# A change to a kernel

A Trainium2 kernel in Tile. Each change is traced through the code before it is run; then its result is given, and at the end why.

## The reference

~~~python
import numpy as np
def setup_inputs():
    batch, n_heads, seq_len, head_dim = 4, 8, 1024, 64
    return {
        "q": np.random.randn(batch, n_heads, seq_len, head_dim).astype(np.float32) * 0.1,
        "k": np.random.randn(batch, n_heads, seq_len, head_dim).astype(np.float32) * 0.1,
        "v": np.random.randn(batch, n_heads, seq_len, head_dim).astype(np.float32) * 0.1,
        "bias": np.random.randn(1, 1, seq_len, seq_len).astype(np.float32) * 0.1,
    }
def reference(q: np.ndarray, k: np.ndarray, v: np.ndarray, bias: np.ndarray) -> np.ndarray:
    head_dim = q.shape[-1]
    scale = 1.0 / np.sqrt(head_dim)
    scores = scale * np.matmul(q, k.transpose(0, 1, 3, 2))
    scores = scores + bias
    scores_max = np.max(scores, axis=-1, keepdims=True)
    attn = np.exp(scores - scores_max) / (np.sum(np.exp(scores - scores_max), axis=-1, keepdims=True) + 1e-8)
    return np.matmul(attn, v).astype(np.float32)
import numpy as _np_drawn
_drawn = setup_inputs
def setup_inputs():
    _np_drawn.random.seed(101306910)
    return _drawn()
~~~

## The kernel

This version passes the check below.

~~~python
from contextlib import ExitStack
import concourse.bass as bass
import concourse.tile as tile
from concourse import mybir
from concourse.masks import make_identity
from concourse._compat import with_exitstack
F32 = mybir.dt.float32
BF = mybir.dt.bfloat16
ACTF = mybir.ActivationFunctionType
ALU = mybir.AluOpType
I32, U16 = mybir.dt.int32, mybir.dt.uint16
@with_exitstack
def kernel_body(
    ctx: ExitStack,
    tc: tile.TileContext,
    q: bass.AP,
    k: bass.AP,
    v: bass.AP,
    bias: bass.AP,
    out: bass.AP,
):
    nc = tc.nc
    B, H, S, D = q.shape
    P = 128
    NCH = S // P
    D1 = D + 1
    NP = B * H // 2
    scale = 1.0 / (D ** 0.5)
    qf = q.rearrange("b (g t) (p c) d -> (b g) p t (c d)", t=2, p=P)
    kf = k.rearrange("b (g t) (p c) d -> (b g) p t (c d)", t=2, p=P)
    vf = v.rearrange("b (g t) (p c) d -> (b g) p t c d", t=2, p=P)
    of = out.rearrange("b h (p c) d -> p (b h) c d", p=P)
    bf_ = bias.rearrange("a b (p c) k -> p (a b c) k", p=P)
    GROUPS = (4, 6, 6)
    RING = 9
    NE = 9
    C0 = 3
    consts = ctx.enter_context(tc.tile_pool(name="consts", bufs=1))
    land = ctx.enter_context(tc.tile_pool(name="land", bufs=3))
    vland = ctx.enter_context(tc.tile_pool(name="vland", bufs=2))
    raw = ctx.enter_context(tc.tile_pool(name="raw", bufs=2))
    kq = ctx.enter_context(tc.tile_pool(name="kq", bufs=RING))
    ep = ctx.enter_context(tc.tile_pool(name="ep", bufs=NE))
    op = ctx.enter_context(tc.tile_pool(name="op", bufs=2))
    dp = ctx.enter_context(tc.tile_pool(name="dp", bufs=2))
    dy = ctx.enter_context(tc.tile_pool(name="dy", bufs=3))
    de = ctx.enter_context(tc.tile_pool(name="de", bufs=2))
    small = ctx.enter_context(tc.tile_pool(name="small", bufs=4))
    ps_s = ctx.enter_context(tc.tile_pool(name="ps_s", bufs=1, space=bass.MemoryType.PSUM))
    ps_x = ctx.enter_context(tc.tile_pool(name="ps_x", bufs=1, space=bass.MemoryType.PSUM))
    ident = consts.tile([P, P], BF)
    ident8 = consts.tile([P, P], BF)
    warm = consts.tile([P, 1], F32)
    sgn = consts.tile([P, 1], F32)
    qs = consts.tile([P, NCH, P], BF)
    qz = [consts.tile([P, NCH, P], BF, name=f"qz{x}") for x in range(2)]
    zeros = consts.tile([P, 512], BF)
    braw = consts.tile([P, NCH, S], BF)
    vall = consts.tile([P, 2 * NP, NCH, D1], BF)
    b0f = dp.tile([P, S], F32, name="df")
    q0f = dy.tile([P, S], I32, name="dy").bitcast(F32)[:, :2 * C0 * D].rearrange("p (t c d) -> p t c d", t=2, d=D)
    q0r = consts.tile([P, 2, NCH - C0, D], BF)
    k0f = dp.tile([P, S], F32, name="dt").rearrange("p (t c d) -> p t c d", t=2, d=D)
    places = [ps_s.tile([P, 2, 512], F32, name=f"pl{x}") for x in range(3)]
    slots = []
    batches = []
    first_pair, split_pair, group_of = set(), set(), {}
    pr0 = 0
    for g, n in enumerate(GROUPS):
        heads = list(range(2 * pr0, 2 * (pr0 + n)))
        rounds = []
        a = (len(heads) * 2 // 3 + 1) // 2 * 2
        tail = [(2, c, h, h == heads[a]) for c in (3, 4) for h in heads[a:]]
        assert len(tail) <= a
        middle = [[(0, 3, h, h == heads[0]), (1, 4, h, h == heads[0])] + tail[i:i + 1] for i, h in enumerate(heads[:a])]
        ends = [[[(x, c + x, h, h == heads[0] and (go or g == 0)) for x in range(3)] for h in heads]
                for go, c in enumerate((5, 0) if g % 2 else (0, 5))]
        rounds = ends[0] + middle + ends[1]
        first_pair.add(pr0)
        group_of[pr0] = g
        split_pair.add(heads[a] // 2)
        for i in range(0, len(rounds), 2):
            b = []
            for r in rounds[i:i + 2]:
                b += range(len(slots), len(slots) + len(r))
                slots += r
            batches.append(b)
        pr0 += n
    last = [s for s in batches[-1] if s >= len(slots) - len(rounds[-1])]
    batches[-1] = batches[-1][:-len(last)]
    batches.append(last)
    NS, NB = len(slots), len(batches)
    batch_of = {s: b for b, ss in enumerate(batches) for s in ss}
    assert sorted(x[1:3] for x in slots) == sorted((c, h) for c in range(NCH) for h in range(2 * NP))
    first_slot = {}
    last_slot = {}
    for s, x in enumerate(slots):
        first_slot.setdefault(x[2] // 2, s)
        last_slot[x[2] // 2] = s
    before = {}
    at_place = {}
    for s, x in enumerate(slots):
        before[s] = at_place.get(x[0])
        at_place[x[0]] = s
    dslots = set()
    may_d = [x[0] == 2 and 24 < s < NS - 18 and not any(y[3] for y in slots[s:s + 4]) for s, x in enumerate(slots)]
    raws, lands, arrs = {}, {}, {}
    def load_k(pr):
        lands[pr, 1] = t = land.tile([P, 2, NCH, D], BF, name="k16")
        nc.gpsimd.dma_start(out=t.rearrange("p t c d -> p t (c d)"), in_=kf[pr])
    def load_q(pr, cs):
        if pr == 0:
            lands[0, 0] = q0r
        elif (pr, 0) not in lands:
            lands[pr, 0] = land.tile([P, 2, NCH, D], BF, name="q16")
        to = lands[pr, 0] if pr == 0 else lands[pr, 0][:, :, cs, :]
        nc.gpsimd.dma_start(out=to.rearrange("p t c d -> p t (c d)"),
                            in_=qf[pr][:, :, cs.start * D:cs.stop * D])
    def side_by_side(pr, x, cs):
        n = cs.stop - cs.start
        raws[pr, x, cs.start] = t = raw.tile([P, NCH, 2, D], BF, name="qk"[x] + "r")
        nc.vector.tensor_copy(t[:, :n].rearrange("p c t d -> p t c d"), lands[pr, x][:] if pr == 0 else lands[pr, x][:, :, cs, :])
    def load_v(pr):
        if pr < GROUPS[0]:
            lands[pr, "v"] = vland.tile([P, 2, NCH, D], BF, name="v16")
            nc.gpsimd.dma_start(out=lands[pr, "v"].rearrange("p t c d -> p t (c d)"),
                                in_=vf[pr].rearrange("p t c d -> p t (c d)"))
            return
        for t in range(2):
            nc.gpsimd.dma_start(out=vall[:, 2 * pr + t, :, :D], in_=vf[pr, :, t])
    def arrays(pr):
        if pr not in arrs:
            t = {x: kq.tile([P, NCH, P], BF, name=x) for x in (("ko", "ke", "qo", "qe") if pr else ("ko", "qo"))}
            if pr in split_pair:
                t["qs"] = qs
            if pr in first_pair:
                t["qz"] = qz[group_of[pr] % 2]
            arrs[pr] = t
        return arrs[pr]
    def linked(pr):
        return pr + 1 < NP
    def transposes(pr, which, c0, n, tag, px=None, at=0, to=None):
        if px is None:
            px = ps_x.tile([P, n, P], BF, tag=tag, name="px")
        for c in range(at, to or n):
            nc.tensor.transpose(px[:, c, :], raws[pr, which, c0][:, c].rearrange("p t d -> p (t d)"), ident[:])
        return px
    def copy_out(pr, which, c0, n, px):
        t = arrays(pr)
        cs = slice(c0, c0 + n)
        if which:
            nc.vector.tensor_copy(t["ko"][:, cs, :], px[:])
        else:
            nc.vector.tensor_scalar(t["qo"][:, cs, :], px[:], sgn[:], None, op0=ALU.mult)
    def double(pr, which, c0, n, part, w):
        t = arrays(pr)
        cs = slice(c0, c0 + n)
        rows = slice(D, P) if part == 1 else slice(0, D)
        to = arrays(pr + 1) if part == 1 else t
        if which:
            w.tensor_copy(to["ke"][rows, cs, :], t["ko"][rows, cs, :])
        else:
            w.tensor_scalar(to[("qe", "qe", "qs", "qz")[part]][rows, cs, :], t["qo"][rows, cs, :], -1.0, 1.0,
                            op0=ALU.mult, op1=ALU.mult)
    def parts(pr, which):
        return ([0] if pr else []) + ([1] if linked(pr) else []) + (
            [] if which else [2] * (pr in split_pair) + [3] * (pr in first_pair))
    def operands(s):
        x, c, h, start = slots[s]
        pr = h // 2
        t = arrs[pr]
        if start:
            return t["ko"], t["qz"] if pr in first_pair else t["qs"]
        return (t["ko"], t["qo"]) if h % 2 else (t["ke"], t["qe"])
    def fill_half(s, b, what):
        x, c, h, start = slots[s]
        kk, qq = operands(s)
        for i in range(4):
            kc = 4 * b + i
            to = places[x][:, b, i * P:(i + 1) * P]
            if what == "b":
                nc.tensor.matmul(to, braw[:, c, :].rearrange("p (kp kc) -> p kc kp", kc=NCH)[:, kc, :], ident8[:],
                                 start=i == 0, stop=False, skip_group_check=True)
            else:
                nc.tensor.matmul(to, kk[:, kc, :], qq[:, c, :], start=False, stop=True, skip_group_check=True)
    def fill(s):
        for what in "bs" if slots[s][3] else "s":
            for b in range(2):
                fill_half(s, b, what)
    etile = {}
    def exp(s):
        etile[s] = ep.tile([P, NCH, P], BF, name="E")
        e = etile[s].rearrange("p (b c) q -> p b (c q)", b=2)
        n = 1 if s == 0 else 2
        for i in range(0, 2, n):
            nc.scalar.activation(e[:, i:i + n].rearrange("p b x -> p (b x)"),
                                 places[slots[s][0]][:, i:i + n].rearrange("p b x -> p (b x)"), ACTF.Exp, scale=scale)
    G, Q, V = 2.1636577, 0.079166021, 8.3923227
    LOG2E = 1.4426950408889634
    N = NCH * P
    def d_steps(s):
        t = {}
        w = nc.vector
        def fixed():
            t["y"] = dy.tile([P, N], I32, name="dy")
            t["lo"] = t["y"].bitcast(U16).rearrange("p (q w) -> p q w", w=2)[:, :, 0]
            w.tensor_scalar(t["y"][:], places[slots[s][0]].rearrange("p b x -> p (b x)"), scale * LOG2E * 65536.0,
                            127.0 * 65536.0, op0=ALU.mult, op1=ALU.add)
        def frac():
            t["f"] = dp.tile([P, N], F32, name="df")
            w.tensor_scalar(t["f"][:], t["lo"], G / 65536.0, None, op0=ALU.mult)
        def roots():
            t["t"] = dp.tile([P, N], F32, name="dt")
            w.scalar_tensor_tensor(t["t"][:], t["f"][:], -G, t["f"][:], op0=ALU.add, op1=ALU.mult)
        def rest():
            w.scalar_tensor_tensor(t["f"][:], t["t"][:], Q, t["f"][:], op0=ALU.mult, op1=ALU.add)
        def curve():
            w.scalar_tensor_tensor(t["t"][:], t["f"][:], V, t["t"][:], op0=ALU.add, op1=ALU.mult)
        def last():
            etile[s] = de.tile([P, NCH, P], BF, name="de")
            w.scalar_tensor_tensor(etile[s].bitcast(U16).rearrange("p c q -> p (c q)"), t["y"][:], 1.0 / 512.0, t["t"][:],
                                   op0=ALU.mult, op1=ALU.add)
        return [(1140, fixed), (605, frac), (1135, roots), (1135, rest), (1135, curve), (1135, last)]
    bank = {}
    def av(s, b, tag):
        if b not in bank:
            bank[b] = [ps_x.tile([P, 7, D1], F32, tag=tag, name="po"), []]
        po, units = bank[b]
        j = len(units)
        units.append(s)
        h = slots[s][2]
        for kc in range(NCH):
            nc.tensor.matmul(po[:, j, :], etile[s][:, kc, :], vall[:, h, kc, :], start=j == 0 and kc == 0,
                             stop=kc == NCH - 1, skip_group_check=True)
    def evac(b):
        po, units = bank[b]
        n = len(units)
        rs = small.tile([P, 7, 1], F32, name="rs")
        nc.vector.reciprocal(rs[:, :n, :], po[:, :n, D:D1])
        ob = op.tile([P, 7, D], F32, name="ob")
        nc.vector.tensor_tensor(ob[:, :n, :], po[:, :n, :D], rs[:, :n, :].to_broadcast([P, n, D]), op=ALU.mult)
        stores = []
        j = 0
        while j < n:
            x, c, h, start = slots[units[j]]
            i = j + 1
            while i < n and slots[units[i]][1:3] == (c + i - j, h):
                i += 1
            stores.append((of[:, h, c:c + i - j, :], ob[:, j:i, :]))
            j = i
        return stores
    with tc.manual_schedule():
        half = NCH // 2
        nc.sync.dma_start(out=q0f[:], in_=qf[0][:, :, :C0 * D].rearrange("p t (c d) -> p t c d", d=D))
        nc.scalar.dma_start(out=b0f[:], in_=bf_[:, 0, :])
        for i in range(2):
            nc.sync.dma_start(out=k0f[:, :, i * half:(i + 1) * half].rearrange("p t c d -> p t (c d)"),
                              in_=kf[0][:, :, i * half * D:(i + 1) * half * D])
        nc.vector.memset(zeros[:], 0.0)
        nc.vector.memset(warm[:], 0.0)
        nc.vector.memset(sgn[:D, :], -1.0)
        nc.vector.memset(sgn[D:, :], 1.0)
        nc.scalar.activation(warm[:], warm[:], ACTF.Exp)
        make_identity(nc, ident[:])
        nc.gpsimd.memset(qz[0][D:, :, :], 0.0)
        nc.gpsimd.memset(qs[D:, :, :], 0.0)
        first, rest = slice(0, C0), slice(C0, NCH)
        for c in (1, 2):
            nc.gpsimd.dma_start(out=braw[:, c, :], in_=bf_[:, c, :])
        load_k(1)
        load_q(1, first)
        load_v(0)
        load_k(2)
        load_q(2, first)
        load_v(1)
        load_k(3)
        load_q(3, first)
        nc.gpsimd.dma_start(out=braw[:, 3, :], in_=bf_[:, 3, :])
        for i in range(10):
            nc.tensor.matmul(places[2][:, 0, :], zeros[:, :P], zeros[:], start=True, stop=True)
        qr0 = raws[0, 0, 0] = consts.tile([P, C0, 2, D], BF, name="qr0")
        kr0 = [raw.tile([P, NCH, 2, D], BF, name="kr") for i in range(2)]
        raws[0, 1, 0], raws[0, 1, half] = kr0
        t0 = arrays(0)
        nc.vector.memset(vall[:, :, :, D:D1], 1.0)
        nc.vector.memset(qz[1][D:, :, :], 0.0)
        nc.vector.tensor_scalar(ident8[:], ident[:], 1.0 / scale, None, op0=ALU.mult)
        nc.vector.tensor_copy(qr0.rearrange("p c t d -> p t c d"), q0f[:])
        nc.vector.tensor_copy(kr0[0][:, :half].rearrange("p c t d -> p t c d"), k0f[:, :, :half])
        nc.scalar.copy(braw[:, 0, :], b0f[:])
        nc.scalar.copy(kr0[1][:, :half].rearrange("p c t d -> p t c d"), k0f[:, :, half:])
        pq = transposes(0, 0, 0, C0, "xa")
        pk = transposes(0, 1, 0, half, "xb")
        nc.vector.tensor_scalar(t0["qz"][:D, :C0, :], pq[:D], 1.0, None, op0=ALU.mult)
        copy_out(0, 1, 0, half, pk)
        copy_out(0, 0, 0, C0, pq)
        for i in range(2):
            fill_half(0, i, "b")
        fill_half(0, 0, "s")
        copy_out(0, 1, half, half, transposes(0, 1, half, half, "xb"))
        fill_half(0, 1, "s")
        double(0, 1, 0, NCH, 1, nc.vector)
        double(0, 0, 0, C0, 1, nc.vector)
        load_q(0, rest)
        load_v(2)
        load_q(3, rest)
        nc.gpsimd.dma_start(out=braw[:, 4, :], in_=bf_[:, 4, :])
        load_q(1, rest)
        load_q(2, rest)
        load_v(3)
        for c in range(5, NCH):
            nc.gpsimd.dma_start(out=braw[:, c, :], in_=bf_[:, c, :])
        FILL, AV = 450, 265
        L_PE, L_ACT, L_DVE = 205, 210, 140
        EXP = 906
        ISSUE, COPY = 70, 4000
        T0 = 7400.0
        bias_at = {0: T0, 1: 8300, 2: 9700, 3: 20800, 4: 25600, 5: 30500, 6: 32000, 7: 33500}
        land_at = {(1, 1, 0): 11300, (1, 0, 0): 12100, (2, 1, 0): 15200, (2, 0, 0): 15800, (3, 1, 0): 18700,
                   (3, 0, 0): 19300, (0, 0, C0): 21700, (3, 0, C0): 24200, (1, 0, C0): 26600, (2, 0, C0): 27600}
        v_at, vland_at = {}, {0: 13600, 1: 17200, 2: 23200, 3: 29200}
        t_dma = 33500
        t_pe, t_act, t_dve, t_pool = T0, T0, T0, T0 + 20000
        filled, used = {0: T0 + L_PE}, {}
        av_done = {}
        e_at = {}
        x_free = {"xa": T0, "xb": T0}
        ready = {("ko", 0): T0, ("qo", 0, 0): T0, ("qz", 0, 0): T0, ("qe1", 1, 0): T0 + 800, ("ke1", 1): T0 + 800}
        raw_at = {}
        q_items = [(p, 0, 0, C0) for p in range(1, GROUPS[0])] + [(p, 0, C0, NCH - C0) for p in (0, 3, 1, 2)]
        q_items += [(p, 0, 0, NCH) for p in range(GROUPS[0], NP)]
        k_items = [(p, 1, 0, NCH) for p in range(1, NP)]
        n1 = GROUPS[0] - 1
        pieces = [y for x in zip(k_items[:n1], q_items[:n1]) for y in x] + q_items[n1:n1 + GROUPS[0]]
        pieces += [y for x in zip(k_items[n1:], q_items[n1 + GROUPS[0]:]) for y in x]
        need_at = {}
        for p, which, c0, n in pieces:
            need_at[p, which, c0] = min(s for s, x in enumerate(slots) if x[2] // 2 == p and (c0 == 0 or x[1] >= c0))
        queue = {x: [s for s, y in enumerate(slots) if y[0] == x] for x in range(3)}
        queue[0].pop(0)
        next_fill, next_act = 1, 0
        avq = list(range(NS))
        acts = [0]
        dav = []
        dve_q = []
        b_tag = {}
        half_done = []
        waiting, free_lands, loads = [], set(), list(range(GROUPS[0], NP))
        sp_q, t_sp = [], T0
        AHEAD = 60
        DEP = 115
        ROOM = 5000
        MARGIN = 250
        WINDOW = 4
        def part(pr, c):
            return C0 if pr < GROUPS[0] and c >= C0 else 0
        def keys(s):
            x, c, h, start = slots[s]
            pr = h // 2
            if start:
                return [("ko", pr), ("qz" if pr in first_pair else "qs", pr, part(pr, c))]
            if h % 2:
                return [("ko", pr), ("qo", pr, part(pr, c))]
            return [("ke", pr), ("ke1", pr), ("qe", pr, part(pr, c)), ("qe1", pr, part(pr - 1, c))]
        def arrange(pr, which, c0, n):
            if (pr, which, c0) not in land_at:
                waiting.append((pr, which, c0, n))
                return
            urgent = need_at[pr, which, c0] - next_fill < 12
            cost = 90 + 40 * n
            def run(t2):
                side_by_side(pr, which, slice(c0, c0 + n))
                raw_at[pr, which, c0] = t2 + cost + L_DVE
                if which == 0 and c0 + n == NCH:
                    free_lands.add(pr)
                    while loads and loads[0] - 3 in free_lands:
                        load(loads.pop(0), t2)
            dve_q.append((land_at[pr, which, c0], 0 if urgent else 2, cost, run))
        def load(pr, t):
            load_k(pr)
            load_q(pr, slice(0, NCH))
            land_at[pr, 1, 0] = dma(pool(t, 750), 1800)
            land_at[pr, 0, 0] = dma(pool(t, 750), 1800)
            for p in [pr - 1] * (pr > GROUPS[0]) + [pr] * (pr + 1 == NP):
                load_v(p)
                v_at[p] = dma(pool(0, 1900), 4800)
            for x in [x for x in waiting if x[0] == pr]:
                waiting.remove(x)
                arrange(*x)
        def move_v(pr):
            def run(t2):
                nc.vector.tensor_copy(vall[:, 2 * pr:2 * pr + 2, :, :D], lands[pr, "v"][:])
                v_at[pr] = t2 + 340 + L_DVE
            dve_q.append((vland_at[pr], 0.3, 340, run))
        def dma(at, cost):
            nonlocal t_dma
            t_dma = max(t_dma, at) + cost
            return t_dma + 2500
        def doubles(pr, which, c0, n, t2, urgent):
            for x in parts(pr, which):
                key = (("ke", "ke1")[x], pr + (x == 1)) if which else (("qe", "qe1", "qs", "qz")[x], pr + (x == 1), c0)
                if which and pr >= GROUPS[0]:
                    sp_q.append((t2 + L_DVE, lambda t3, x=x, key=key: copy_k(pr, x, key, t3)))
                elif which or urgent:
                    cost = 90 + 38 * n
                    def run(t3, x=x, key=key, cost=cost):
                        double(pr, which, c0, n, x, nc.vector)
                        ready[key] = t3 + cost + L_DVE
                    dve_q.append((t2, 0.2 if urgent else 2, cost, run))
                else:
                    double(pr, which, c0, n, x, nc.gpsimd)
                    pool(t2)
                    ready[key] = pool(0, 125 * n + 100) + 300
        def copy_k(pr, x, key, t):
            rows = slice(D, P) if x else slice(0, D)
            nc.sync.dma_start(out=arrays(pr + x)["ke"][rows], in_=arrs[pr]["ko"][rows])
            ready[key] = t + COPY
        def get(key):
            return ready.get(key)
        def act_free(s=None):
            t = t_act
            for j in range(next_act, len(acts)):
                t = max(t, filled[acts[j]]) + EXP
                if acts[j] == s:
                    break
            return t
        def fill_ready(s):
            p = before[s]
            t = 0.0
            if p is not None:
                if p in used:
                    t = used[p]
                elif p in filled and p not in dslots:
                    t = act_free(p) + L_ACT
                else:
                    return None
            for key in keys(s):
                if get(key) is None:
                    return None
                t = max(t, get(key))
            if slots[s][3]:
                if slots[s][1] not in bias_at:
                    return None
                t = max(t, bias_at[slots[s][1]])
            return t
        def pe_cands():
            out = []
            for x in range(3):
                if not queue[x] or queue[x][0] > next_fill + WINDOW:
                    continue
                s = queue[x][0]
                r = fill_ready(s)
                if r is not None and (before[s] is None or before[s] in used):
                    cost = FILL * (2 if slots[s][3] else 1)
                    def do(t, s=s, x=x, cost=cost):
                        nonlocal next_fill
                        fill(s)
                        filled[s] = t + cost + L_PE
                        queue[x].pop(0)
                        next_fill = min([y[0] for y in queue.values() if y], default=NS)
                        if may_d[s] and backlog(t) < ROOM:
                            dslots.add(s)
                            avq.remove(s)
                            start_d(s)
                        else:
                            acts.append(s)
                    out.append((max(t_pe, r), cost, do, 0, s))
            if avq:
                s = avq[0]
                b = batch_of[s]
                if s in e_at and slots[s][2] // 2 in v_at:
                    r = max(e_at[s], v_at[slots[s][2] // 2])
                    tag = b_tag.get(b)
                    if tag is None:
                        f, tag = min((x_free[y], y) for y in x_free)
                        r = max(r, f)
                    if r < 1e11:
                        def do(t, s=s, b=b, tag=tag):
                            b_tag[b] = tag
                            x_free[tag] = 1e12
                            av(s, b, tag)
                            avq.pop(0)
                            av_done[s] = t + AV
                            rest = [y for y in avq if batch_of[y] == b]
                            if not rest:
                                while dav and dav[0][0] <= t + AV + 300 and len(bank[b][1]) < 7:
                                    y = dav.pop(0)[1]
                                    av(y, b, tag)
                                    t += AV
                                close(b, tag, t + AV + L_PE)
                        out.append((max(t_pe, r), AV, do, 1, 0))
            elif dav:
                r, s = dav[0]
                f, tag = min((x_free[y], y) for y in x_free)
                r = max(r, f)
                if r < 1e11:
                    def do(t, s=s, tag=tag):
                        dav.pop(0)
                        x_free[tag] = 1e12
                        av(s, NB + s, tag)
                        close(NB + s, tag, t + AV + L_PE)
                    out.append((max(t_pe, r), AV, do, 1, 0))
            if pieces:
                pr, which, c0, n = pieces[0]
                need = need_at[pr, which, c0]
                ring = pr + 1 - RING
                lag = len([s for s in avq[:NE] if s in e_at])
                if ((pr, which, c0) in raw_at and next_fill >= need - AHEAD and (ring < 0 or last_slot[ring] < next_fill)
                        and (lag < 6 or need - next_fill < 8 or half_done)):
                    f, tag = half_done[0] if half_done else min((x_free[y], y) for y in x_free)
                    r = max(f, raw_at[pr, which, c0])
                    to = n if half_done else (n + 1) // 2
                    cost = (n // 2 if half_done else to) * 56
                    urgent = need - next_fill < 12
                    if r < 1e11:
                        def begin(t, pr=pr, which=which, c0=c0, n=n, tag=tag, to=to):
                            px = transposes(pr, which, c0, n, tag, to=to)
                            x_free[tag] = 1e12
                            half_done[:] = [(t, tag), px, to]
                        def end(t, pr=pr, which=which, c0=c0, n=n, tag=tag, cost=cost):
                            pieces.pop(0)
                            px = transposes(pr, which, c0, n, tag, px=half_done[1], at=half_done[2])
                            half_done.clear()
                            items = k_items if which else q_items
                            i = items.index((pr, which, c0, n)) + 2
                            if i < len(items):
                                arrange(*items[i])
                            def run(t2):
                                copy_out(pr, which, c0, n, px)
                                done = t2 + 60 * n + 150
                                x_free[tag] = done + L_DVE
                                if which:
                                    ready["ko", pr] = done + L_DVE
                                else:
                                    ready["qo", pr, c0] = done + L_DVE
                                doubles(pr, which, c0, n, done, urgent)
                            dve_q.append((t + cost + L_PE, 0 if urgent else 2, 60 * n + 150, run))
                        out.append((max(t_pe, r), cost, end if half_done else begin, 2 if next_fill < need - 9 else 0.5, 0))
            return out
        def pool(at, cost=0):
            nonlocal t_pool
            t_pool = max(t_pool, at) + cost
            return t_pool
        def close(b, tag, t):
            units = bank[b][1]
            cost = 230 + 120 + 67 * len(units)
            def run(t2):
                for to, of_ in evac(b):
                    sp_q.append((t2 + cost + L_DVE, lambda t3, to=to, of_=of_: nc.sync.dma_start(out=to, in_=of_)))
                x_free[tag] = t2 + cost + L_DVE
            dve_q.append((t, 1, cost, run))
        chains, d_wait = [], []
        def backlog(t):
            x = max(0, t_dve - t) + sum(y[2] for y in dve_q if y[0] < t + 3000 and y[1] < 3)
            return x + sum(sum(y[0] for y in c) for c in chains) / 2 + sum(sum(y[0] for y in c[1:]) for r, s, c in d_wait) / 2
        def start_d(s):
            steps = d_steps(s)
            def first(t):
                steps[0][1]()
                used[s] = t + steps[0][0] + L_DVE
                d_wait.append((t + steps[0][0] + DEP, s, steps))
                next_chain(t)
            dve_q.append((filled[s], 0.5, steps[0][0], first))
        def next_chain(t):
            if d_wait and len(chains) < 2:
                r, s, steps = d_wait.pop(0)
                chains.append(steps[1:])
                step(s, chains[-1], max(r, t))
        def step(s, left, t):
            cost = left[0][0]
            def run(t2):
                left.pop(0)[1]()
                if left:
                    step(s, left, t2 + cost + DEP)
                    return
                dav.append((t2 + cost + L_DVE, s))
                chains[:] = [x for x in chains if x is not left]
                next_chain(t2 + cost)
            dve_q.append((t, 3, cost, run))
        def pe_pick():
            c = pe_cands()
            if not c:
                return None
            fills = [x for x in c if x[3] == 0]
            others = [x for x in c if x[3] != 0]
            now = [x for x in fills if x[0] <= t_pe]
            if now:
                return min(now, key=lambda x: x[4])
            limit = 1e12
            r = [y for y in (fill_ready(z[0]) for z in queue.values() if z and z[0] <= next_fill + WINDOW) if y is not None]
            if r:
                limit = max(min(r), act_free() - FILL - L_PE - MARGIN)
            ok = [x for x in others if x[0] + x[1] <= limit]
            return min(ok + fills, key=lambda x: (x[0], x[3])) if ok + fills else None
        def dve_pick():
            if not dve_q:
                return None
            best = min(dve_q, key=lambda x: (max(x[0], t_dve), x[1]))
            start = max(best[0], t_dve)
            if best[1] >= 3:
                soon = [x for x in dve_q if x[1] < 3 and x[0] < start + 350]
                if soon:
                    best = min(soon, key=lambda x: (x[0], x[1]))
            return best
        for pr in range(GROUPS[0]):
            move_v(pr)
        for x in k_items[:2] + q_items[:2]:
            arrange(*x)
        while next_fill < NS or next_act < len(acts) or avq or dav or dve_q or sp_q:
            c = []
            if next_act < len(acts):
                s = acts[next_act]
                if next_act < NE or acts[next_act - NE] in av_done:
                    r = max(t_act, filled[s], av_done[acts[next_act - NE]] if next_act >= NE else 0)
                    c.append((r, 0))
            d = dve_pick()
            if d:
                c.append((max(t_dve, d[0]), 1))
            p = pe_pick()
            if p:
                c.append((p[0], 2))
            if sp_q:
                o = min(sp_q, key=lambda x: x[0])
                c.append((max(t_sp, o[0]), 3))
            if not c:
                p = min(pe_cands(), key=lambda x: x[0])
                c.append((p[0], 2))
            t, who = min(c)
            if who == 0:
                s = acts[next_act]
                exp(s)
                t_act = t + EXP
                next_act += 1
                used[s] = e_at[s] = t_act + L_ACT
            elif who == 1:
                dve_q.remove(d)
                t_dve = t + d[2]
                d[3](t)
            elif who == 3:
                sp_q.remove(o)
                t_sp = t + ISSUE
                o[1](t)
            else:
                t_pe = t + p[1]
                p[2](t)
_INS = ['q', 'k', 'v', 'bias']
_OUTS = [((4, 8, 1024, 64), 'float32')]
def kernel(**inputs):
    import numpy as _np
    import concourse.bacc as _bacc
    import concourse.tile as _tile
    from concourse import mybir as _mybir
    from concourse.bass_utils import run_bass_kernel_spmd as _run
    nc = _bacc.Bacc("TRN2", target_bir_lowering=False, num_devices=1)
    arrays, args = {}, []
    for name in _INS:
        a = _np.ascontiguousarray(inputs[name])
        if a.dtype.kind in "iu":
            a = a.astype(_np.int64)
        arrays[f"in_{name}_dram"] = a
        args.append(nc.dram_tensor(f"in_{name}_dram", a.shape, _mybir.dt.from_np(a.dtype), kind="ExternalInput").ap())
    for i, (shape, dtype) in enumerate(_OUTS):
        dt = _mybir.dt.from_np(_np.dtype(dtype))
        args.append(nc.dram_tensor(f"out_{i}_dram", shape, dt, kind="ExternalOutput").ap())
    with _tile.TileContext(nc) as tc:
        kernel_body(tc, *args)
    r = _run(nc, [arrays], core_ids=[0])
    got = tuple(r.results[0][f"out_{i}_dram"] for i in range(len(_OUTS)))
    return got[0]
~~~

## The check

Each version is built for the chip and then run in the instruction-level simulator with its race detector on. The run must end, and the outputs must be finite and agree with the reference within bounds. A version can fail by a data race, a semaphore race, a deadlock, NaN or inf, wrong values, a read of memory that it has not written, or a refusal by the build. The simulator fills memory that was never written with NaN and refuses most reads of bytes that still belong to an earlier tile. Tile gives a tile its slot at its first write; tiles of one tag take their slots in the order in which the code first writes them, while other ready work may be reordered; a deadlock over slots is found when the kernel is built.

## Change 1, to the kernel above

~~~diff
--- before.py
+++ after.py
@@ -33,6 +33,7 @@
     bf_ = bias.rearrange("a b (p c) k -> p (a b c) k", p=P)
     GROUPS = (4, 6, 6)
     RING = 9
+    TURNED = 10
     NE = 9
     C0 = 3
     consts = ctx.enter_context(tc.tile_pool(name="consts", bufs=1))
@@ -137,6 +138,22 @@
                 t["qz"] = qz[group_of[pr] % 2]
             arrs[pr] = t
         return arrs[pr]
+    HALF = 205
+    def layout_steps(pr, which):
+        l = lands[pr, which]
+        t = {}
+        def new(x):
+            raws[pr, which, x] = t[x] = raw.tile([P, NCH, 2, D], BF, name="qk"[which] + "r")
+            return t[x]
+        if which:
+            return [(410, lambda: nc.vector.tensor_copy(new(0).rearrange("p c t d -> p t c d"), l[:]))]
+        minus = lambda to, of: nc.vector.tensor_scalar(to, of, -1.0, None, op0=ALU.mult)
+        return [(HALF, lambda: minus(new(0)[:, :, 0, :], l[:, 0])),
+                (HALF, lambda: nc.vector.tensor_copy(t[0][:, :, 1, :], l[:, 1])),
+                (HALF, lambda: nc.vector.tensor_copy(new(1)[:, :, 0, :], l[:, 0])),
+                (HALF, lambda: minus(t[1][:, :, 1, :], lands[pr - 1, 0][:, 1]))]
+    def turn(to, of):
+        nc.sync.dma_start_transpose(to[:], of.rearrange("p c t d -> p c (t d)"))
     def linked(pr):
         return pr + 1 < NP
     def transposes(pr, which, c0, n, tag, px=None, at=0, to=None):
@@ -163,7 +180,7 @@
             w.tensor_scalar(to[("qe", "qe", "qs", "qz")[part]][rows, cs, :], t["qo"][rows, cs, :], -1.0, 1.0,
                             op0=ALU.mult, op1=ALU.mult)
     def parts(pr, which):
-        return ([0] if pr else []) + ([1] if linked(pr) else []) + (
+        return ([0] if pr else []) + ([1] if linked(pr) and (which or pr + 1 < TURNED) else []) + (
             [] if which else [2] * (pr in split_pair) + [3] * (pr in first_pair))
     def operands(s):
         x, c, h, start = slots[s]
@@ -328,8 +345,8 @@
         ready = {("ko", 0): T0, ("qo", 0, 0): T0, ("qz", 0, 0): T0, ("qe1", 1, 0): T0 + 800, ("ke1", 1): T0 + 800}
         raw_at = {}
         q_items = [(p, 0, 0, C0) for p in range(1, GROUPS[0])] + [(p, 0, C0, NCH - C0) for p in (0, 3, 1, 2)]
-        q_items += [(p, 0, 0, NCH) for p in range(GROUPS[0], NP)]
-        k_items = [(p, 1, 0, NCH) for p in range(1, NP)]
+        q_items += [(p, 0, 0, NCH) for p in range(GROUPS[0], TURNED)]
+        k_items = [(p, 1, 0, NCH) for p in range(1, TURNED)]
         n1 = GROUPS[0] - 1
         pieces = [y for x in zip(k_items[:n1], q_items[:n1]) for y in x] + q_items[n1:n1 + GROUPS[0]]
         pieces += [y for x in zip(k_items[n1:], q_items[n1 + GROUPS[0]:]) for y in x]
@@ -347,6 +364,7 @@
         half_done = []
         waiting, free_lands, loads = [], set(), list(range(GROUPS[0], NP))
         sp_q, t_sp = [], T0
+        turns, turned, t_turn = [(p, x) for p in range(TURNED, NP) for x in (1, 0)], {}, T0
         AHEAD = 60
         DEP = 115
         ROOM = 5000
@@ -371,7 +389,7 @@
             def run(t2):
                 side_by_side(pr, which, slice(c0, c0 + n))
                 raw_at[pr, which, c0] = t2 + cost + L_DVE
-                if which == 0 and c0 + n == NCH:
+                if which == 0 and c0 + n == NCH and pr + 1 < TURNED:
                     free_lands.add(pr)
                     while loads and loads[0] - 3 in free_lands:
                         load(loads.pop(0), t2)
@@ -387,6 +405,51 @@
             for x in [x for x in waiting if x[0] == pr]:
                 waiting.remove(x)
                 arrange(*x)
+        def advance():
+            while turns:
+                pr, which = turns[0]
+                ring = pr + 1 - RING
+                if ((pr, which, 0) not in land_at or next_fill < first_slot[pr] - AHEAD or last_slot[ring] >= next_fill
+                        or any(y[1] == which for y in pieces) or pr > TURNED and (pr - 1, which) not in turned
+                        or which == 0 and pr in split_pair and any(
+                            x[3] and x[2] // 2 in split_pair and x[2] // 2 < pr for x in slots[next_fill:])):
+                    return
+                turns.pop(0)
+                prio = 0 if first_slot[pr] - next_fill < 12 else 2
+                steps = layout_steps(pr, which)
+                left = list(steps)
+                def run(t, pr=pr, which=which, left=left, prio=prio):
+                    cost, step = left.pop(0)
+                    step()
+                    if left:
+                        dve_q.append((t + cost, prio, cost, run))
+                        return
+                    if which == 0:
+                        free_lands.add(pr - 1)
+                        while loads and loads[0] - 3 in free_lands:
+                            load(loads.pop(0), t)
+                    sp_q.append((t + cost + L_DVE, lambda t2: turn_k(pr, t2) if which else turn_q(pr, t2)))
+                dve_q.append((max(land_at[pr, which, 0], turned.get((pr - 1, which), 0)), prio, steps[0][0], run))
+        def turning(to, of, t):
+            nonlocal t_turn, t_sp
+            turn(to, of)
+            t_sp += 1230
+            t_turn = max(t_turn, t) + 2700
+            return t_turn + 2200
+        def turn_k(pr, t):
+            done = turned[pr, 1] = ready["ko", pr] = turning(arrays(pr)["ko"], raws[pr, 1, 0], t)
+            for x in (0, 1)[:NP - pr]:
+                sp_q.append((done, lambda t2, x=x: copy_k(pr, x, (("ke", "ke1")[x], pr + x), t2)))
+        def turn_q(pr, t):
+            a = arrays(pr)
+            ready["qo", pr, 0] = turning(a["qo"], raws[pr, 0, 0], t)
+            done = turned[pr, 0] = ready["qe", pr, 0] = ready["qe1", pr, 0] = turning(a["qe"], raws[pr, 0, 1], t)
+            for x in ("qs", "qz"):
+                if x in a:
+                    def copy(t2, x=x):
+                        nc.sync.dma_start(out=a[x][:D], in_=a["qe"][:D])
+                        ready[x, pr, 0] = t2 + COPY
+                    sp_q.append((done, copy))
         def move_v(pr):
             def run(t2):
                 nc.vector.tensor_copy(vall[:, 2 * pr:2 * pr + 2, :, :D], lands[pr, "v"][:])
@@ -607,6 +670,7 @@
         for x in k_items[:2] + q_items[:2]:
             arrange(*x)
         while next_fill < NS or next_act < len(acts) or avq or dav or dve_q or sp_q:
+            advance()
             c = []
             if next_act < len(acts):
                 s = acts[next_act]
~~~

### Trace

1. Hunks in order.
 (a) `TURNED = 10`, a constant.
 (b) `HALF`, `layout_steps`, `turn`: DVE writes tiles of tags `qr`/`kr` (pool `raw`, bufs=2); an SP transposing DMA reads them.
 (c) `parts` drops part 1 of q when `pr + 1 >= TURNED`.
 (d) `q_items`/`k_items` end at pair 9.
 (e) `turns`, `turned`, `t_turn`.
 (f) `arrange` no longer frees pair 9's land.
 (g) `advance`, `turning`, `turn_k`, `turn_q` write `ko`, `qo`, `qe`, `ke`, `qs`, `qz`.
 (h) `advance()` at each trip of the loop.

2. Are the signs right? The old `qo` is `sgn` times the transpose: rows 0-63 hold -q_even, rows 64-127 +q_odd. The new `new(0)` has `minus` on `l[:, 0]` and a copy of `l[:, 1]`; t is the outer half of the (t d) axis, so the transposed rows agree. The old `qe` is +q_even of pr above and -q_odd of pr-1 below. `new(1)` copies `l[:, 0]` and takes `minus` of `lands[pr - 1, 0][:, 1]`. Negating bf16 is exact, so the cancelling sums in `places` still cancel as before. Layouts agree.

3. Is the transpose legal and of the right shape? `to` is [128, 8, 128] bf16, the source [128, 8, 128] bf16. Swapping the outer and inner axes gives out[(t d), c, p], which is `transposes` for each c. The Trainium skill asks for HWDGE, an SBUF destination, a 2-byte dtype and a partition count divisible by 16; `nc.sync`, SBUF, BF and 128 meet that, and it describes SBUF-to-SBUF transposes. How the builder reads a three-dimensional source is not in the printed lines.

4. Can transposes collide? The Trainium skill's DMA page warns of silent corruption by two transposing streams. Every `turn` goes through `nc.sync`, and no other transposing DMA appears; the skill says that ordinary DMAs beside a transpose need nothing. One stream only.

5. Who writes each operand of pair 10? `ko`: `turn_k`. `ke` upper rows: `copy_k(10, 0)`. `ke` lower rows: pair 9's `doubles`, whose k branch keeps part 1 through `linked(pr) and (which or ...)`, so `copy_k(9, 1)` sets `("ke1", 10)`. `qo` and all of `qe`: `turn_q`, setting `qo`, `qe`, `qe1`. Part 1 of q for pr=9 is dropped since 10 < 10 is false, so nothing overwrites `qe`. Middle pair 12: `(0, 1)[:4]` gives both k copies. Pair 15: `(0, 1)[:1]` gives only part 0, so no `arrays(16)`. Keys in `operands` order are all covered.

6. `qs` and `qz`. For group 2, heads 20..31, a=8, so the split pair is heads[8]//2 = 14 and the first pair 10, with `qz[0]`. Each receives `a["qe"][:D]` = +q_even in rows 0-63; rows 64-127 keep the zeros of the early memsets. Could the write precede old reads? Pair 0's start slots lie in slots 0..63, and pair 10 waits for `next_fill >= 160 - 60`. For `qs`, pair 8's start slots lie in slots 100..123, and `advance` checks `slots[next_fill:]` for any left. Both are ordered in program order, and Tile adds the waits.

7. Do the land tiles live long enough? Pair 10's fourth step reads `lands[9, 0]`. `arrange` frees only where `pr + 1 < TURNED`, so 9 is not freed there. `run` calls `step()` and only after the last one does `free_lands.add(pr - 1)` and then `load(12)`. Slots held at that point are 9, 10, 11: three, as bufs=3. For `k16`, load 12 takes pair 9's k slot. Was that k read emitted? k(10) needs no k in `pieces`, which is popped only after pair 9's `side_by_side` and transposes, and k(10) leaves `turns` before q(10). For load 13: q(11) is popped after k(11), which needs `(10, 1) in turned`, so k(10)'s layout is emitted. Load 15 needs 12, freed by q(13). Chain intact to the end.

8. Are the `raw` slots sound? q takes two `qr` tiles per pair. q(11) waits for `(10, 0) in turned`, set after both `turn` calls, so both earlier readers are already in the program when `new(0)` is written. For q(10), `any(y[1] == which for y in pieces)` is false only after `end` has emitted the last PE transposes. For k, one `kr` per pair and the same gate. No first write stands before a reader it must wait for.

9. The `kq` ring of 9. Pair pr's `ko` reuses that of pr-9, and `copy_k(pr, 1)` first writes `ke` of pr+1, which reuses pair pr-8 (pair 0 has no `ke`). `ring = pr - 8` and `last_slot[ring] >= next_fill` makes it return. pr=10: pair 2, group 0. pr=15: pair 7, whose last slot is 147; pair 15 first needs data at slot 190. Writes of one tag go in pair order, since k(11) follows `turned[10, 1]`. Safe and not stalling.

10. Late binding: `sp_q`'s lambda sits inside `run`, whose `pr`, `which` are defaults, so the loop's later values do not leak; `copy` and the `copy_k` lambdas bind `x`. `l` in `layout_steps` is per call. These close at once.

11. Could SP delay hold `ob` (pool `op`, bufs=2)? `turning` adds 1230 to `t_sp`, so `turn_q` delays stores by about 2.5 us, with k about 3.7 us. A third `evac` would have to be emitted before the first one's stores. A full batch has about six units; at 906 ns per `EXP`, with some units on DVE, batches are several microseconds apart, so two intervals exceed the delay. Not proven by a printed gate, only by the model's numbers; this is the residual slot risk.

12. Does the scheduling loop stop? `advance` depends on lands, `next_fill`, `pieces` and `turned`, and each was shown to progress. `items.index(...) + 2` is guarded by `len(items)`; `zip` pairs six k with six q. The loop needs no test on `turns`, because `next_fill < NS` cannot end without them.

13. DVE operands: `tensor_scalar` and `tensor_copy` on SBUF bf16, all 128 partitions, no PSUM. SBUF does not grow: `raw` tags and sizes are unchanged.

14. Weighing: no fault was found in values, order or slots. The riskiest new access is the read of `lands[pr - 1, 0][:, 1]`, closed by `free_lands.add(pr - 1)` after the last step. What remains is the builder's handling of the three-dimensional transpose, and the `ob` timing. The forecast is that it will pass.

Verdict before the run: it passes the check (chance of passing: 77 in 100).

### Result

The version deadlocked.

~~~text
DeadlockException: Deadlock detected!
Tile dy_2639 (needed by I-2640, InstTensorScalarPtr from kernel.py::224) is waiting for a slot of tag 'dy' (without tag= or offset=, a tile's tag is its name) of pool 'dy' (bufs=3); all of that tag's slots are held by dy_1497, dy_2110, dy_2467.
Tile q16_2904 (needed by I-2905, InstDMACopy from kernel.py::118) is waiting for a slot of tag 'q16' (without tag= or offset=, a tile's tag is its name) of pool 'land' (bufs=3); all of that tag's slots are held by q16_1666, q16_1841, q16_2598.
If the tiles on a line above must be live at the same time, raise bufs= for their tag or give some of them another tag.
  line 729, in kernel: with _tile.TileContext(nc) as tc:
~~~

## Trying a fix

The `dy` line names the first write in `fixed()`: `dy_2639` needs a fourth slot while three older tiles hold all three. A `dy` tile lives until `last()` reads it. Two tiles may be in `chains` and more in `d_wait`, but `backlog(t) < ROOM` limits time, not tiles: one waiting chain counts 5145 / 2, so two chains with two 1135 steps each still admit another slot. `fixed` has priority 0.5, `last` 3; DVE then waits for reads behind it in its own order. The `q16` line likely follows, since pair 11's layout reads stand behind I-2640. Moving pairs from `TURNED` off `pieces` changed DVE's load and exposed this. Admission must count unfinished tiles; SBUF is nearly full, so another 4 KiB buffer does not fit.

~~~diff
--- before.py
+++ after.py
@@ -522,5 +522,5 @@
                         queue[x].pop(0)
                         next_fill = min([y[0] for y in queue.values() if y], default=NS)
-                        if may_d[s] and backlog(t) < ROOM:
+                        if may_d[s] and sum(y not in etile for y in dslots) < 3 and backlog(t) < ROOM:
                             dslots.add(s)
                             avq.remove(s)
~~~

`etile[s]` is set in `last()`, so at most two other admitted chains can be unfinished when a `fixed` is emitted, and a third `dy` slot is then free or freed by earlier DVE work. Refused slots go to `acts`, as before. No memory is added. The altered order may expose timing-dependent `de` or `ob` slots, whose two buffers have no such gate, or a fault in the transposing DMA. Those risks remain moderate. Chance of passing: 71 in 100.

The patched version passed the check.

The run confirms that counting unfinished tiles at admission removes the reported deadlock, and that the rest of change 1 meets the check; the patched version was not run on a chip. It does not show that the `q16` wait followed from the `dy` wait, nor which part of the change shifted the timing. The patch cures the fault. It gives up some slots that `places[2]` would have sent to VectorE; `de` and `op` remain without a count.

## Why change 1 failed

A tag's slots are safe in a fixed engine order only if, once its `bufs` slots have all been taken, no first write stands ahead of every release that could serve it. `dve_pick` takes the lower number first among ready work, so a `fixed` overtakes a `last`. Nothing in change 1 counts the open `dy` tiles; the kernel before the change has the same gate on time, and only its modelled timing kept a further tile from being needed too early.

What tipped it is inferred, not shown: for pairs 10 to 15 the modelled VectorE work falls, 410 and 820 replacing at least 2080 a pair, and `advance` queues one 205 step of q at a time, so `backlog` misses the other 615.

On a chip. The build stops while the instructions are being ordered, so no program exists and nothing reaches a chip.

The trace in hindsight. No step visited `d_steps`, `start_d`, `may_d` or the pool `dy`. Step 12 asked only whether the scheduling loop stops; it does, but it emits an order that Tile cannot place. Step 11 saw that altered timing may break a slot bound, yet tried only `op`; its own sentence "Not proven by a printed gate" applies equally to `dy`. Step 14's "no fault was found in values, order or slots" therefore claimed too much.

That the count does reach four needs the modelled schedule followed far; that nothing prevents it could be read from the printed lines. Step 7's land chain holds in emission order, and the wait of `q16_2904` does not refute it; the patched version passed with that chain unchanged. The recounted slots 147 and 190 of step 9 are right.

To carry over. When a change alters the work of an engine whose order a time model decides, check every rotating tag that the engine writes or reads for a gate that counts open tiles against `bufs`, or for an emission order that puts a release which can serve it ahead of each first write. A gate on estimated time does not bound slots.
